# A change to a kernel

A Trainium2 kernel in raw Bass. Each change is traced through the code before it is run; then its result is given, and at the end why.

## The inputs

From the reference program:

~~~python
D_MODEL = 1024
BATCH = 1
SEQ = 1024
DEPTH = 1
PLE_DIM = 256
EPS = 1e-6
N_HEADS = 8
QK_NOPE = 64
QK_ROPE = 32
QK_HEAD = QK_NOPE + QK_ROPE
V_HEAD = 64
Q_LORA = 256
KV_LORA = 128
ROPE_THETA = 10000.0
Q_BLOCK = 128
ATTN_WIDTH = N_HEADS * V_HEAD
POOL_WINDOWS = (2, 4, 8, 16)
POOL_GROUPS = 4
POOL_WIDTH = 512
POOL_GROUP_DIM = POOL_WIDTH // POOL_GROUPS
N_EXPERTS = 32
TOP_K = 4
D_EXPERT = 1024
SWIGLU_ALPHA = 1.702
SWIGLU_LIMIT = 7.0
EXPERT_BLOCK = 128
IN_SPLITS = (Q_LORA, Q_LORA + KV_LORA, Q_LORA + KV_LORA + QK_ROPE,
             Q_LORA + KV_LORA + QK_ROPE + POOL_WIDTH)
IN_PROJ_WIDTH = Q_LORA + KV_LORA + QK_ROPE + POOL_WIDTH + 2 * D_MODEL
kernel_name = "hybrid_mla_pool_moe_ple_block"
~~~

The reference program's inputs, by name, type and shape:

~~~text
x: float32 [1, 1024, 1024]
p: float32 [1, 1, 1024, 256]
positions: int32 [1, 1024]
g_mix: float32 [1, 1024]
w_in: float32 [1, 1024, 2976]
g_q_lat: float32 [1, 256]
w_q_b: float32 [1, 256, 768]
g_kv_lat: float32 [1, 128]
w_kv_b: float32 [1, 128, 1024]
g_q_head: float32 [1, 96]
g_k_nope: float32 [1, 64]
g_k_rope: float32 [1, 32]
w_pool: float32 [1, 4, 128, 128]
pool_scale: float32 [1, 512]
w_attn_out: float32 [1, 512, 1024]
w_pool_out: float32 [1, 512, 1024]
w_o: float32 [1, 1024, 1024]
g_ffn: float32 [1, 1024]
w_router: float32 [1, 1024, 32]
b_router: float32 [1, 32]
w_gate_up: float32 [1, 32, 1024, 2048]
b_gate_up: float32 [1, 32, 2048]
w_down: float32 [1, 32, 1024, 1024]
b_down: float32 [1, 32, 1024]
g_ple: float32 [1, 1024]
w_ple_gate: float32 [1, 1024, 1024]
w_ple: float32 [1, 256, 1024]
~~~

## The kernel

This version passes the check below. Parts that the changes do not touch are left out, as marked.

~~~python
from contextlib import ExitStack
import numpy as np
import concourse.bass as bass
from concourse import mybir
ALU = mybir.AluOpType
ACT = mybir.ActivationFunctionType
AX = mybir.AxisListType
F32 = mybir.dt.float32
BF16 = mybir.dt.bfloat16
I32 = mybir.dt.int32
U32 = mybir.dt.uint32
P = 128
EPS = 1e-6
ROPE_THETA = 10000.0
SWIGLU_ALPHA = 1.702
SWIGLU_LIMIT = 7.0
TOP_K = 4
POOL_WINDOWS = (2, 4, 8, 16)
NEG = -1e30
BANK = 512
WIDTHS = (160, 156, 152, 148, 144, 140, 136, 132, 128)
WIDTH = WIDTHS[0]
ITEM_ROWS = 64
WARM = 40
ITEM_FIELDS = 3 + len(WIDTHS)
# ... lines 26 to 39 left out
def pair_loop(eng, tiles, body, first=0):
# ... lines 41 to 43 left out
def view(arena, start, *dims):
    flat = arena[:, start:start + int(np.prod(dims))]
    if len(dims) == 1:
        return flat
    names = "abc"[:len(dims)]
    return flat.rearrange(
        f"p ({' '.join(names)}) -> p {' '.join(names)}", **{n: d for n, d in zip(names, dims)})
def build(nc, x, p, positions, g_mix, w_in, g_q_lat, w_q_b, g_kv_lat, w_kv_b, g_q_head, g_k_nope,
          g_k_rope, w_pool, pool_scale, w_attn_out, w_pool_out, w_o, g_ffn, w_router, b_router,
          w_gate_up, b_gate_up, w_down, b_down, g_ple, w_ple_gate, w_ple, out):
    S, D = x.shape[1:]
    T = S // P
    K = D // P
# ... lines 57 to 61 left out
    V = w_kv_b.shape[2] // H - NOPE
    LAT = QL + KL + ROPE
    G, C = w_pool.shape[1:3]
# ... lines 65 to 67 left out
    E = w_router.shape[2]
    FF = w_down.shape[2]
    KF = FF // P
# ... lines 71 to 76 left out
    ROWS = S * TOP_K
# ... lines 78 to 84 left out
    y_dram = nc.dram_tensor("expert_rows", [S * TOP_K + WIDTH, D], F32).ap()
    item_dram = nc.dram_tensor("items", [ITEM_ROWS, ITEM_FIELDS], I32).ap()
    with ExitStack() as top:
        def sb(name, shape, dt=F32, ctx=top):
            return ctx.enter_context(nc.sbuf_tensor(name, shape, dt))
        arena_w = sb("arena_w", [P, 3 * 8192])
        arena_h = sb("arena_h", [P, 8192])
        arena_m = sb("arena_m", [P, 8192])
        arena_a = sb("arena_a", [P, 8192])
        ident = sb("ident", [P, P])
# ... lines 95 to 100 left out
        items = sb("items_row", [1, ITEM_ROWS * ITEM_FIELDS], I32)
        bias_gu = sb("bias_gu", [P, E * 2 * KF])
        bias_dn = sb("bias_dn", [P, E * K])
        pairs = [top.enter_context(nc.psum_tensor(f"banks{2 * i}", [P, 2 * BANK], F32)) for i in range(4)]
        banks = [pairs[i // 2][:, i % 2 * BANK:(i % 2 + 1) * BANK] for i in range(8)]
        always = top.enter_context(nc.semaphore("always"))
        def wait_value(eng, sem, value):
            if not isinstance(value, int):
                value = eng.to_reg(value)
                eng.wait_ge(always, 1)
            eng.wait_ge(sem, value)
# ... lines 112 to 123 left out
        gate_first = [[view(arena_w, spare_w + 6144 + BANK * (2 * n + j), BANK) for j in (0, 1)] for n in (0, 1)]
# ... lines 125 to 134 left out
        KH = K // 2
# ... lines 136 to 142 left out
            def sem(n):
                if n not in sems:
                    sems[n] = ctx.enter_context(nc.semaphore(f"{name}_{n}"))
                return sems[n]
# ... lines 147 to 204 left out
        def front():
            ctx, sem = stage("front")
            PAD = POOL_WINDOWS[-1]
            with ctx:
# ... lines 209 to 230 left out
                TW = PAD + P
# ... lines 232 to 292 left out
                                           base=0, pattern=[[-1, P]], channel_multiplier=1).then_inc(sem("ident"), 1)
# ... lines 294 to 420 left out
                        pe.wait_ge(sem("ident"), 1)
# ... lines 422 to 452 left out
                        def gates(n, j, blocks=range(K)):
                            if n == 0 and j == 0:
                                pe.wait_ge(sem("w_gates"), 32)
                            if n == 1 and j == 0:
                                pe.wait_ge(sem("k_tmp"), T)
                                pe.wait_ge(sem("v_kept"), T)
                            if n == 1 and j == 1:
                                pe.wait_ge(sem("gate_read"), 2)
                            for k in blocks:
                                m = pe.matmul(GATES[n][j][:, :], wg_first[j][:, k, :], hT[:, k, n * BANK:(n + 1) * BANK],
                                              start=(k == 0), stop=(k == K - 1))
                            if K - 1 in blocks:
                                m.then_inc(sem("gates_psum"), 1)
# ... lines 466 to 568 left out
                        act.activation(bias_gu[:, :], BL[:, :], ACT.Copy).then_inc(sem("bias_gu"), 1)
# ... lines 570 to 577 left out
                            act.wait_ge(sem("gates_psum"), order)
# ... lines 579 to 727 left out
                        dve.wait_ge(sem("gates_psum"), 4)
# ... lines 729 to 873 left out
        def merge():
            ctx, sem = stage("merge")
            with ctx:
                WB = 0
# ... lines 878 to 889 left out
                with nc.Block() as block:
# ... lines 891 to 918 left out
                    def _(pe):
                        def column(c, b):
                            def product(bank, w, src, start=True, stop=True):
                                for k in range(KH):
                                    m = pe.matmul(bank[:, :], w[:, k, :], src[:, k, :], start=(start and k == 0), stop=(stop and k == KH - 1),
                                                  skip_group_check=True)
                                m.then_inc(sem("prod"), 1)
                            wait_value(pe, sem(f"w{b}"), 32 * c + 32 * b)
                            wait_value(pe, sem("sig"), 4 * c)
                            wait_value(pe, sem("sums"), 5 * c)
# ... lines 929 to 931 left out
                                pe.wait_ge(sem("halves"), 4)
# ... lines 933 to 937 left out
                            wait_value(pe, sem("sums"), 5 * c + 2)
                            product(G2, wgp[b][:, KH:K, :], s4, start=False)
                            wait_value(pe, sem("sums"), 5 * c + 3)
                            product(G3, t4, a22, start=False)
                            for n in (0, 1):
                                half = slice(n * BANK, (n + 1) * BANK)
# ... lines 944 to 968 left out
                    def _(act):
                        def column(c, b):
                            wait_value(act, sem("prod"), 7 * c - 6)
                            wait_value(act, sem("sums"), 5 * c)
                            act.activation(u2, G0[:, :], ACT.Copy).then_inc(sem("p1"), 1)
                            wait_value(act, sem("prod"), 7 * c - 2)
# ... lines 975 to 977 left out
                                wait_value(act, sem("sums"), 5 * c + (3 + j))
# ... lines 979 to 986 left out
                    def _(dve):
# ... lines 988 to 992 left out
                            wait_value(dve, sem("prod"), 7 * c - 5)
                            dve.tensor_tensor(u2, G1[:, :], u2, ALU.add).then_inc(sem("sums"), 1)
                            wait_value(dve, sem("prod"), 7 * c - 4)
                            wait_value(dve, sem("sums"), 5 * c + 1)
                            dve.tensor_tensor(sig[1][1], G2[:, :], u2, ALU.add).then_inc(sem("sums"), 1)
                            wait_value(dve, sem("prod"), 7 * c - 3)
                            wait_value(dve, sem("sums"), 5 * c + 2)
                            dve.tensor_tensor(sig[1][1], G3[:, :], sig[1][1], ALU.add).then_inc(sem("sums"), 1)
                            wait_value(dve, sem("prod"), 7 * c - 1)
                            dve.tensor_tensor(sig[0][1], G2[:, :], u2, ALU.add).then_inc(sem("sums"), 1)
                            wait_value(dve, sem("prod"), 7 * c)
                            dve.tensor_tensor(sig[1][0], G3[:, :], u2, ALU.add).then_inc(sem("sums"), 1)
# ... lines 1005 to 1009 left out
                        dve.sem_inc(sem("sums"), 5)
                        dve.tensor_tensor(s1, a21, a22, ALU.add).then_inc(sem("halves"), 1)
                        dve.wait_ge(sem("halves"), 1)
                        dve.tensor_tensor(s2, s1, a11, ALU.subtract).then_inc(sem("halves"), 1)
                        dve.tensor_tensor(s3, a11, a21, ALU.subtract).then_inc(sem("halves"), 1)
# ... lines 1015 to 1020 left out
                                dve.wait_ge(sem("halves"), 3)
                                dve.tensor_tensor(s4, a12, s2, ALU.subtract).then_inc(sem("halves"), 1)
# ... lines 1023 to 1027 left out
                    def _(pool):
                        def differences(c, b):
                            wait_value(pool, sem(f"w{b}"), 32 * c + 32 * b)
                            if not (isinstance(c, int) and c == 1):
                                wait_value(pool, sem("prod"), 7 * c - 7)
                            b11, b21 = wga[b][:, 0:KH, :], wga[b][:, KH:K, :]
                            b12, b22 = wgp[b][:, 0:KH, :], wgp[b][:, KH:K, :]
# ... lines 1035 to 1055 left out
        CW = 4 * P
        CT = CW // P
        CH = FF // CW
        wg = [view(arena_w, 2 * K * CW * c, K, CW) for c in range(CH)]
        wu = [view(arena_w, 2 * K * CW * c + K * CW, K, CW) for c in range(CH)]
        wd = view(arena_w, 2 * K * FF, KF, D)
        w_gu_here = [top.enter_context(nc.semaphore(f"w_gu{c}")) for c in range(CH)]
# ... lines 1063 to 1068 left out
        REST = WIDTH - P
        xg = view(arena_a, 0, D)
# ... lines 1071 to 1076 left out
        rows_listed, rows_here, rows_split = (top.enter_context(nc.semaphore(n)) for n in ("rows_listed", "rows_here", "rows_split"))
# ... lines 1078 to 1088 left out
        part = view(arena_h, 5130, 1)
# ... lines 1090 to 1096 left out
        def route():
            ctx, sem = stage("route")
            with ctx:
# ... lines 1100 to 1122 left out
                with nc.Block() as block:
                    @block.sync
                    def _(sp):
# ... lines 1126 to 1135 left out
                            sp.dma_start(x1_dram[n * P:(n + 1) * P, :], x1[b]).then_inc(sem("stored"), 16)
                            sp.dma_start(h2_dram[n * P:(n + 1) * P, :], h2[b]).then_inc(sem("stored"), 16)
                            sp.wait_ge(sem("stored"), 32 * n + 32)
# ... lines 1139 to 1142 left out
                    def _(pool):
# ... lines 1144 to 1182 left out
                        pool.wait_ge(sem("stored"), 32 * T)
# ... lines 1184 to 1187 left out
                    def _(pe):
# ... lines 1189 to 1231 left out
                        for j in (0, 1):
                            pe.matmul(LG[:, 2 * E + j:2 * E + j + 1], found[:, j * P:(j + 1) * P], one, start=True, stop=True,
                                      skip_group_check=True).then_inc(sem("first_psum"), 1)
# ... lines 1235 to 1237 left out
                    def _(act):
# ... lines 1239 to 1257 left out
                    def _(dve):
                        done = [0]
# ... lines 1260 to 1268 left out
                        def norm(n, b):
# ... lines 1270 to 1272 left out
                            for j in (0, 1):
                                half = slice(j * BANK, (j + 1) * BANK)
# ... lines 1275 to 1347 left out
        def experts():
            ctx, sem = stage("ex")
            with ctx:
                y_a = view(arena_a, 2 * D, D)
                y_b = view(arena_a, 3 * D, 2, P)
                xT = view(arena_a, 4 * D, K, WIDTH)
                actT = view(arena_a, 4 * D + K * WIDTH, KF, WIDTH)
                gc, sg, gs = ([view(arena_m, WIDTH * (2 * j + b), WIDTH) for b in (0, 1)] for j in range(3))
                uc = [view(arena_m, WIDTH * (8 + j), WIDTH) for j in range(3)]
                bias = view(arena_m, 11 * WIDTH, 3 * K)
# ... lines 1358 to 1363 left out
                NW = len(WIDTHS)
                lo = view(arena_h, 6084, 1)
                bounds = view(arena_h, 6128, NW)
                ranked = view(arena_h, 6096, E)
                wider = view(arena_a, 7168 + 3 * P, NW, E)
                key, cls, oh, first, shift_e, nit = (view(arena_a, 7840 + E * j, E) for j in range(6))
                ahead, items_ahead = (view(arena_h, at, E, E) for at in (6144, 7168))
                oh_all = view(arena_h, 6144, T * TOP_K, E)
                fields = view(arena_h, 6016, ITEM_FIELDS)
                fields_i = view(arena_h, 6032, ITEM_FIELDS).bitcast(I32)
                yT = view(arena_m, 12 * WIDTH, K, P)
                yR = view(arena_m, 12 * WIDTH + K * P, K, REST)
                GU, TX, DN, YA, YB = banks[0:3], banks[3], banks[4:6], banks[6], banks[7]
                x_rest, x_bank = YB, (TX, YA)
# ... lines 1378 to 1383 stand in the diff
                    return eng.value_load(items[0:1, bass.ds(where, 1)], min_val=lo, max_val=hi)
                def first_narrow(eng):
                    return field(eng, 0, 3 + NARROW, NARROW + 2, E + S * TOP_K // WIDTH)
                def n_items(eng):
                    return field(eng, 0, 2 + len(WIDTHS), E, E + S * TOP_K // WIDTH)
                with nc.Block() as block:
                    @block.sync
                    def _(sp):
                        def load(i, is_narrow=False):
                            e = field(sp, i, 0, 0, E - 1)
                            for c in range(CH):
                                wait_value(sp, sem("gu_psum"), KF * i + (CT * c + CT))
                                load_gate_up(sp, e, c)
                            wait_value(sp, sem("dn_psum"), K * i)
                            load_down(sp, e)
                            if is_narrow:
                                wait_value(sp, sem("y_kept"), 3 * i + 3)
                                sp.dma_start(bias_row, b_down[0][bass.ds(e, 1)].partition_broadcast(P).rearrange("p o d -> p (o d)")).then_inc(sem("bias_row"), 16)
# ... lines 1402 to 1408 left out
                        sp.sem_inc(sem("bias_row"), 32)
# ... lines 1410 to 1414 left out
                        narrow = first_narrow(sp)
                        with sp.Fori(2, narrow) as i:
                            load(i)
                            sp.sem_inc(sem("bias_row"), 16)
                        with sp.Fori(narrow, n_items(sp)) as i:
                            load(i, True)
                        wait_value(sp, sem("bias_row"), 16 * n_items(sp))
                        sp.wait_ge(sem("ple"), 64)
                    @block.gpsimd
                    def _(pool):
# ... lines 1425 to 1433 left out
                            wait_value(pool, sem("x_psum"), 2 * i + 2)
# ... lines 1435 to 1437 left out
                    def _(pe):
                        def turn_x(i, rest):
                            wait_value(pe, rows_here, 32 * i + 32)
                            if not isinstance(i, int):
                                wait_value(pe, sem("y_kept"), 3 * i)
                            if rest:
                                for h in (0, 1):
                                    pe.transpose(x_rest[:, h * P:(h + 1) * P], xq[:, h * P:(h + 1) * P], ident[:, :])
                            for j, bank in enumerate(x_bank):
                                for h in range(4):
                                    d = 4 * j + h
                                    m = pe.transpose(bank[:, h * P:(h + 1) * P], xg[:, d * P:(d + 1) * P], ident[:, :])
                                m.then_inc(sem("x_psum"), 1)
                        def gate_up(i, width, during=nothing, pending=True):
                            wait_value(pe, sem("xT_first"), 2 * i + 2)
                            wait_value(pe, sem("xT_last"), i + 1)
                            for f in range(KF):
                                during(f, 0)
                                c, at = f // CT, (f % CT) * P
                                if f % CT == 0:
                                    wait_value(pe, w_gu_here[c], 32 * i + 32)
                                if f >= 3:
                                    wait_value(pe, sem("gu_read"), KF * i + (f - 2))
                                for w, to in ((wg, 0), (wu, WIDTH)):
                                    for k in range(K):
                                        m = pe.matmul(GU[f % 3][:, to:to + width], w[c][:, k, at:at + P], xT[:, k, 0:width],
                                                      start=(k == 0), stop=(k == K - 1), skip_group_check=True)
                                m.then_inc(sem("gu_psum"), 1)
                                if f == 0 and pending:
                                    turn_y(K * i, K - 1, True)
                        def down(i, width, during=nothing):
                            def part(d, k):
                                return pe.matmul(DN[d % 2][:, 0:width], wd[:, k, d * P:(d + 1) * P], actT[:, k, 0:width],
                                                 start=(k == 0), stop=(k == KF - 1), skip_group_check=True)
# ... lines 1472 to 1477 left out
                            wait_value(pe, sem("act"), KF * i + KF)
                            part(0, KF - 1).then_inc(sem("dn_psum"), 1)
                            for k in range(KF // 2, KF):
                                m = part(1, k)
                            m.then_inc(sem("dn_psum"), 1)
                            wait_value(pe, sem("xT_last"), i + 2)
                            turn_y(K * i + 1, 0, width > P)
                            for d in range(2, K):
                                during(d, 1)
                                wait_value(pe, sem("yT"), K * i + d)
                                for k in range(KF):
                                    m = part(d, k)
                                m.then_inc(sem("dn_psum"), 1)
                                if d == 5:
                                    wait_value(pe, sem("y_kept"), 3 * i + 4)
# ... lines 1493 to 1513 stand in the diff
                            if rest and d % 4 == 3:
                                h = d // 4
                                pe.transpose(YB[:, h * P:(h + 1) * P], yR[:, 4 * h:4 * h + 4, :].rearrange("p k t -> p (k t)"), ident[:, :])
                            pe.transpose(YA[:, at], yT[:, d, :], ident[:, :]).then_inc(sem("y_psum"), 1)
                        def item(i, width):
                            gate_up(i, width)
                            turn_x(i + 1, width > P)
                            down(i, width)
                        bounds = []
# ... lines 1523 to 1528 left out
                        pe.sem_inc(sem("gu_psum"), KF)
                        turn_x(0, True)
                        gate_up(0, WIDTH, read_bound)
                        turn_x(1, True)
                        down(0, WIDTH, read_bound)
                        n = bounds[-1]
                        for first, end, width in zip([1] + bounds[:-2], bounds[:-1], WIDTHS):
# ... lines 1536 to 1549 stand in the diff
                                m = pe.transpose(bank[:, j * P:(j + 1) * P], p_rows[:, 4 * half + j, k * P:(k + 1) * P], ident[:, :])
                            m.then_inc(sem("p_psum"), 1)
                        pe.wait_ge(sem("pT"), KP)
                        embed(pe, 0, (GU[0], GU[1]))
                    @block.scalar
                    def _(act):
                        def keep_x(i):
                            wait_value(act, sem("x_psum"), 2 * i + 1)
                            act.activation(xT[:, 0:4, 0:P], TX[:, :].rearrange("p (k t) -> p k t", t=P), ACT.Copy).then_inc(sem("xT_first"), 1)
                            if isinstance(i, int) and i == 0:
                                act.wait_ge(sem("x_psum"), 2)
# ... lines 1561 to 1577 stand in the diff
                                at = slice(half * BANK, (half + 1) * BANK)
                                act.activation(y_a[:, at], YA[:, :], ACT.Copy).then_inc(sem("y_kept"), 1)
                            act.activation(y_b.rearrange("p h c -> p (h c)"), YB[:, 0:2 * P], ACT.Copy).then_inc(sem("y_kept"), 1)
                            row = 0 if isinstance(i, int) else field(act, i, 2, 0, ROWS)
                            wait_value(act, sem("y_kept"), 3 * i + 6)
                            act.dma_start(y_dram[bass.ds(row, P), :], y_a).then_inc(sem("stored"), 16)
                            for h in (0, 1):
                                to = y_dram[bass.ds(row + P, REST), h * BANK:(h + 1) * BANK]
                                act.dma_start(to.rearrange("r (j c) -> j r c", c=P), y_b[:, h, :]).then_inc(sem("stored"), 16)
                        act.wait_ge(sem("shifted"), 1)
                        act.activation(expo, expo, ACT.Exp).then_inc(sem("expo"), 1)
                        act.sem_inc(sem("stored"), 48)
                        act.sem_inc(sem("y_kept"), 3)
                        keep_x(0)
                        expert_item(0)
                        act.wait_ge(sem("table"), 32)
# ... lines 1594 to 1601 stand in the diff
                        def keep_x(i):
                            wait_value(dve, sem("x_psum"), 2 * i + 2)
                            dve.tensor_copy(xT[:, 4:8, 0:P], x_bank[1][:, :].rearrange("p (k t) -> p k t", t=P)).then_inc(sem("xT_last"), 1)
                        done = [0]
                        def then(instruction):
                            instruction.then_inc(sem("chain"), 1)
                            done[0] += 1
                            dve.wait_ge(sem("chain"), done[0])
# ... lines 1610 to 1644 left out
                        def gates_and_rows():
                            dve.wait_ge(sem("expo"), 1)
                            then(dve.tensor_reduce(esum, expo, AX.X, ALU.add))
                            then(dve.reciprocal(ersum, esum))
                            then(dve.tensor_tensor(gates_all[:, :, :], expo, ersum.unsqueeze(2).broadcast_to([P, T, TOP_K]), ALU.mult))
                            then(dve.tensor_tensor(shift_e, row_e, start_e, ALU.subtract))
                            then(dve.tensor_tensor(oh_all, iota_e[:, :].unsqueeze(1).broadcast_to([P, T * TOP_K, E]),
                                                   e_all.rearrange("p t k -> p (t k)").unsqueeze(2).broadcast_to([P, T * TOP_K, E]), ALU.is_equal))
                            then(dve.tensor_tensor(oh_all, oh_all, shift_e.unsqueeze(1).broadcast_to([P, T * TOP_K, E]), ALU.mult))
# ... lines 1654 to 1660 stand in the diff
                            dve.tensor_copy(bias[:, 2 * KF:2 * KF + K], bias_dn[:, bass.ds(e * K, K)]).then_inc(sem("bias"), 1)
                            wait_value(dve, sem("bias"), i + 1)
                            def swiglu(f):
                                wait_value(dve, sem("sg"), KF * i + (f + 1))
                                dve.tensor_tensor(gs[f % 2], gc[f % 2], sg[f % 2], ALU.mult).then_inc(sem("gs"), 1)
                                wait_value(dve, sem("gs"), KF * i + (f + 1))
                                dve.scalar_tensor_tensor(actT[:, f, :], uc[f % 3], 1.0 - SWIGLU_LIMIT, gs[f % 2], ALU.max, ALU.mult).then_inc(sem("act"), 1)
                            for f in range(KF):
                                wait_value(dve, sem("gu_psum"), KF * i + (f + 1 + KF))
                                bank = GU[f % 3]
                                dve.tensor_scalar(gc[f % 2], bank[:, 0:WIDTH], bias[:, f:f + 1], SWIGLU_LIMIT, ALU.add, ALU.min).then_inc(sem("gc"), 1)
                                dve.tensor_scalar(uc[f % 3], bank[:, WIDTH:2 * WIDTH], bias[:, KF + f:KF + f + 1], 1.0 + SWIGLU_LIMIT,
                                                  ALU.add, ALU.min).then_inc(sem("gu_read"), 1)
                                if f:
# ... lines 1675 to 1688 stand in the diff
                                    wait_value(dve, sem("y_psum"), K * i + 1)
                                dve.tensor_scalar(yR[:, d, :], DN[d % 2][:, P:WIDTH], bias[:, 2 * KF + d:2 * KF + d + 1], None, ALU.add)
                                dve.tensor_scalar(yT[:, d, :], DN[d % 2][:, 0:P], bias[:, 2 * KF + d:2 * KF + d + 1], None, ALU.add
                                                  ).then_inc(sem("yT"), 1)
                            wait_value(dve, sem("yT"), K * i + (K + 1))
                        dve.memset(yR[:, :, :], 0.0)
                        dve.memset(yT[:, :, :], 0.0).then_inc(sem("yT"), 1)
                        dve.tensor_tensor(expo, top_all[:, :, 0:TOP_K], top_all[:, :, 0:1].broadcast_to([P, T, TOP_K]),
                                          ALU.subtract).then_inc(sem("shifted"), 1)
                        item_table()
                        expert_item(0)
                        gates_and_rows()
                        dve.wait_ge(sem("table"), 32)
# ... lines 1702 to 1709 stand in the diff
                            dve.tensor_copy(pT[:, k, half * BANK:(half + 1) * BANK], bank[:, :]).then_inc(sem("pT"), 1)
        def combine():
            ctx, sem = stage("comb")
            with ctx:
                w_gate = view(arena_h, 0, K, D)
                yg = [[view(arena_w, D * (4 * b + j), D) for j in range(TOP_K)] for b in (0, 1)]
                x1, xn, outt, xnT_flat = ([view(arena_w, D * (8 + 2 * j + b), D) for b in (0, 1)] for j in range(4))
# ... lines 1717 to 1724 left out
                halves = [slice(j * BANK, (j + 1) * BANK) for j in (0, 1)]
# ... lines 1726 to 1729 left out
                def gate_into(n, j, part):
                    bank = gate_banks[n % 2][j] if j < 2 else gate_banks[(n + 1) % 2][0]
                    return bank[:, 0:part.stop - part.start]
                xnT = [view(arena_w, D * (14 + b), K, P) for b in (0, 1)]
                with nc.Block() as block:
                    @block.sync
                    def _(sp):
# ... lines 1737 to 1753 left out
                    def _(pool):
# ... lines 1755 to 1765 left out
                    def _(dve):
                        def sum_rows(n):
# ... lines 1768 to 1771 left out
                            for j in range(TOP_K):
                                last = j == TOP_K - 1
                                dve.wait_ge(sem(f"y{b}_{j}"), 16 * (n // 2 + 1))
                                if j:
                                    dve.wait_ge(sem("part"), 3 * n + j)
                                dve.scalar_tensor_tensor(x2[n % 3], yg[b][j], gts[b][:, j:j + 1], x1[b] if j == 0 else x2[n % 3],
                                                         ALU.mult, ALU.add).then_inc(sem("summed" if last else "part"), 1)
                        def scale(n):
# ... lines 1780 to 1794 left out
                                dve.tensor_tensor(outt[b][:, part], emb[:, n, part], sig[:, part], ALU.mult).then_inc(sem("gated"), 1)
                                dve.wait_ge(sem("gated"), 2 * n + j + 1)
# ... lines 1797 to 1811 left out
                    def _(act):
# ... lines 1813 to 1849 left out
                    def _(pe):
# ... lines 1851 to 1862 left out
                        def gate(n, j):
                            part = pieces(n)[j]
# ... lines 1865 to 1913 left out
~~~

## The check

Each version is built for the chip and then run in the instruction-level simulator with its race detector on. The run must end, and the outputs must be finite and agree with the reference within bounds. A version can fail by a data race, a semaphore race, a deadlock, NaN or inf, wrong values, a read of memory that it has not written, or a refusal by the build. The simulator fills memory that was never written with NaN and refuses most reads of bytes that still belong to an earlier tile.

## Change 1, to the kernel above

~~~diff
--- before.py
+++ after.py
@@ -1378,6 +1378,26 @@
                 bias_row = view(arena_a, 6656, D)
                 halves = [slice(j * BANK, (j + 1) * BANK) for j in (0, 1)]
                 NARROW = len(WIDTHS) - 2
+                TH = P // 2
+                KH = K // 2
+                QB = CW // 2
+                more = sb("ex_more", [P, 3 * QB], ctx=ctx)
+                x11, x12, x21, x22 = (xT[:, k:k + KH, t:t + TH] for t in (0, TH) for k in (0, KH))
+                sum1, sum2, sum3 = (view(arena_a, 1280 + KH * TH * q, KH, TH) for q in range(3))
+                sum4 = view(arena_a, 3328, KH, TH)
+                wsum = view(arena_m, 1920, KH, CW)
+                own_banks = [[bank[:, h * QB:(h + 1) * QB] for bank in (banks[c], YA, banks[2]) for h in (0, 1)] for c in range(CH)]
+                both, up_first = more[:, 0:QB], more[:, QB:2 * QB]
+                gate_last, up_last, gate_first = more[:, 2 * QB:3 * QB], view(arena_a, 3584, QB), view(arena_a, 3840, QB)
+                gate_t, up_t0, up_t1 = (bank[:, :].rearrange("p (j u h t) -> p j u h t", j=2, u=2, h=2) for bank in (YB, banks[0], banks[1]))
+                up_t = (up_t0, up_t1)
+                gate_b, sig_b, up_b = ([view(arena_m, 2 * P * (2 * q + b), 2 * P) for b in (0, 1)] for q in range(3))
+                GATED_LIMIT = float(SWIGLU_LIMIT / (1.0 + np.exp(-SWIGLU_ALPHA * SWIGLU_LIMIT)))
+                def row_item(narrow, j):
+                    return nc.s_assert_within(narrow + j, 1, E + S * TOP_K // WIDTH,
+                                              skip_runtime_bounds_check_because="j stays below the number of items less narrow")
+                def quarters(c):
+                    return wg[c][:, 0:KH, :], wu[c][:, 0:KH, :], wg[c][:, KH:K, :], wu[c][:, KH:K, :]
                 p_bank = (TX, GU[2], YA, YB)
                 def field(eng, i, f, lo, hi):
                     where = i * ITEM_FIELDS + f
@@ -1493,21 +1513,72 @@
                                 if d == 4:
                                     wait_value(pe, sem("xT_first"), 2 * i + 4)
                                 turn_y(K * i + d, d - 1, width > P)
+                        def gate_up_rows(i, j):
+                            def product(at, x, w, start=True, stop=True, last=False):
+                                for k in range(KH):
+                                    for h in (0, 1):
+                                        m = pe.matmul(at[h * TH:(h + 1) * TH, :], x[:, k, :], w[:, k, h * QB:(h + 1) * QB],
+                                                      start=(start and k == 0), stop=(stop and k == KH - 1), skip_group_check=True)
+                                if last:
+                                    m.then_inc(sem("gu_psum"), CT)
+                                else:
+                                    m.then_inc(sem("prod"), 1)
+                            for c in range(CH):
+                                b11, b12, b21, b22 = quarters(c)
+                                p12, p4, p3, p6, p5, p7 = own_banks[c]
+                                wait_value(pe, w_gu_here[c], 32 * i + 32)
+                                product(p12, x11, b11, stop=False)
+                                if c:
+                                    wait_value(pe, sem("gated"), 6 * j + 3)
+                                else:
+                                    wait_value(pe, sem("y_kept"), 3 * i + 3)
+                                    wait_value(pe, sem("x_sums"), 4 * j + 4)
+                                product(p3, sum4, b22)
+                                wait_value(pe, sem("first_kept"), 4 * j + (2 * c + 1))
+                                product(p12, x12, b21, start=False)
+                                if c:
+                                    turn_gates(j, 0)
+                                wait_value(pe, sem("w_sums"), 8 * j + (4 * c + 1))
+                                product(p5, sum1, wsum)
+                                wait_value(pe, sem("w_sums"), 8 * j + (4 * c + 2))
+                                product(p7, sum3, b12)
+                                wait_value(pe, sem("w_sums"), 8 * j + (4 * c + 3))
+                                product(p6, sum2, b11)
+                                wait_value(pe, sem("w_sums"), 8 * j + (4 * c + 4))
+                                wait_value(pe, sem("first_kept"), 4 * j + (2 * c + 2))
+                                product(p4, x22, b21, last=True)
+                        def turn_gates(j, c):
+                            wait_value(pe, sem("gated"), 6 * j + (3 * c + 3))
+                            wait_value(pe, sem("first_kept"), 4 * j + (2 * c + 2))
+                            if c:
+                                wait_value(pe, sem("up_b"), 4 * j + 2)
+                            for bank, rows in ((YB, (gate_first, gate_last)), (banks[c], (up_first, up_last))):
+                                for q in (0, 1):
+                                    for u in (0, 1):
+                                        m = pe.transpose(bank[:, (2 * q + u) * P:(2 * q + u + 1) * P], rows[u][:, q * P:(q + 1) * P], ident[:, :])
+                            m.then_inc(sem("gates_psum"), 1)
+                        def turn_x_rows(i, j):
+                            wait_value(pe, rows_here, 32 * i + 32)
+                            for half, bank in enumerate(x_bank):
+                                if half:
+                                    wait_value(pe, sem("gated"), 6 * j + 6)
+                                for h in range(4):
+                                    d = 4 * half + h
+                                    m = pe.transpose(bank[:, h * P:(h + 1) * P], xg[:, d * P:(d + 1) * P], ident[:, :])
+                                m.then_inc(sem("x_psum"), 1)
                         def down_rows(i):
                             def part(j, k):
                                 return pe.matmul(DN[j][:, :], actT[:, k, 0:P], wd[:, k, halves[j]], start=(k == 0), stop=(k == KF - 1))
                             wait_value(pe, w_dn_here, 16 * i + 16)
-                            wait_value(pe, sem("y_kept"), 3 * i + 3)
-                            for k in range(KF - 1):
-                                wait_value(pe, sem("act"), KF * i + (k + 1))
-                                part(0, k)
-                            for k in range(KF // 2):
-                                part(1, k)
-                            wait_value(pe, sem("act"), KF * i + KF)
-                            part(0, KF - 1).then_inc(sem("dn_psum"), K // 2)
-                            for k in range(KF // 2, KF):
-                                m = part(1, k)
-                            m.then_inc(sem("dn_psum"), K // 2)
+                            for c in range(CH):
+                                for j in (0, 1):
+                                    for q in (0, 1):
+                                        if j == 0:
+                                            wait_value(pe, sem("act"), KF * i + (CT * c + 2 * q + 2))
+                                        for k in (CT * c + q, CT * c + 2 + q):
+                                            m = part(j, k)
+                                    if c == CH - 1:
+                                        m.then_inc(sem("dn_psum"), K // 2)
                         def turn_y(before, d, rest):
                             wait_value(pe, sem("yT"), before + 1)
                             at = slice((d % 4) * P, (d % 4 + 1) * P)
@@ -1536,14 +1607,15 @@
                             with pe.Fori(first, end) as i:
                                 item(i, width)
                         turn_y(K * bounds[NARROW], K - 1, True)
-                        with pe.Fori(bounds[NARROW], n) as i:
-                            gate_up(i, P, pending=False)
-                            turn_x(i + 1, False)
+                        with pe.Fori(0, n - bounds[NARROW]) as j:
+                            i = row_item(bounds[NARROW], j)
+                            gate_up_rows(i, j)
+                            turn_x_rows(i + 1, j)
+                            turn_gates(j, 1)
                             down_rows(i)
                         pe.wait_ge(sem("ple"), 64)
                         wait_value(pe, sem("xT_first"), 2 * n + 2)
                         wait_value(pe, sem("xT_last"), n + 1)
-                        wait_value(pe, sem("gu_read"), KF * n)
                         for q, bank in enumerate(p_bank):
                             half, k = q // 2, q % 2
                             for j in range(4):
@@ -1561,17 +1633,49 @@
                                 act.activation(xT[:, 4:8, 0:P], x_bank[1][:, :].rearrange("p (k t) -> p k t", t=P), ACT.Copy).then_inc(sem("xT_last"), 1)
                             act.activation(xT[:, :, P:WIDTH].rearrange("p (j h) r -> p h j r", h=2),
                                            x_rest[:, 0:2 * P].rearrange("p (h j r) -> p h j r", h=2, r=REST), ACT.Copy).then_inc(sem("xT_first"), 1)
-                        def expert_item(i, is_narrow=False):
+                        def rows_item(i, j):
+                            def keep_sum(c):
+                                wait_value(act, sem("prod"), 12 * j + (6 * c + 1))
+                                if c:
+                                    wait_value(act, sem("sums"), 6 * j + 3)
+                                act.activation(both, own_banks[c][0], ACT.Copy).then_inc(sem("first_kept"), 1)
+                            def keep_first(c):
+                                wait_value(act, sem("prod"), 12 * j + (6 * c + 3))
+                                act.activation(gate_first, own_banks[c][0], ACT.Copy).then_inc(sem("first_kept"), 1)
+                            def gates(c):
+                                wait_value(act, sem("gates_psum"), 2 * j + (c + 1))
+                                for q in (0, 1):
+                                    for h in (0, 1):
+                                        f = CT * c + 2 * h + q
+                                        act.activation(gate_b[q][:, h * P:(h + 1) * P].rearrange("p (u t) -> p u t", u=2), gate_t[:, q, :, h, :],
+                                                       ACT.Identity, bias=bias[:, f:f + 1]).then_inc(sem("gate_b"), 1)
+                                    wait_value(act, sem("gate_b"), 8 * j + (4 * c + 2 * q + 2))
+                                    act.activation(sig_b[q], gate_b[q], ACT.Sigmoid, scale=SWIGLU_ALPHA).then_inc(sem("sig_b"), 1)
+                                    for h in (0, 1):
+                                        f = KF + CT * c + 2 * h + q
+                                        m = act.activation(up_b[q][:, h * P:(h + 1) * P].rearrange("p (u t) -> p u t", u=2), up_t[c][:, q, :, h, :],
+                                                           ACT.Identity, bias=bias[:, f:f + 1])
+                                    m.then_inc(sem("up_b"), 1)
+                            wait_value(act, sem("bias"), i + 1)
+                            keep_sum(0)
+                            keep_first(0)
+                            keep_sum(1)
+                            gates(0)
+                            keep_first(1)
+                            wait_value(act, sem("x_psum"), 2 * i + 3)
+                            act.activation(xT[:, 0:4, 0:P], TX[:, :].rearrange("p (k t) -> p k t", t=P), ACT.Copy).then_inc(sem("xT_first"), 2)
+                            wait_value(act, sem("x_psum"), 2 * i + 4)
+                            act.activation(xT[:, 4:8, 0:P], YA[:, :].rearrange("p (k t) -> p k t", t=P), ACT.Copy).then_inc(sem("xT_last"), 1)
+                            gates(1)
+                            row = field(act, i, 2, 0, ROWS)
+                            wait_value(act, sem("y_kept"), 3 * i + 6)
+                            for lo, hi in ((0, 48), (48, 96), (96, P)):
+                                act.dma_start(y_dram[bass.ds(row + lo, hi - lo), :], y_a[lo:hi, :]).then_inc(sem("stored"), 16)
+                        def expert_item(i):
                             for f in range(KF):
                                 wait_value(act, sem("gc"), KF * i + (f + 1))
                                 act.activation(sg[f % 2], gc[f % 2], ACT.Sigmoid, scale=SWIGLU_ALPHA).then_inc(sem("sg"), 1)
                             keep_x(i + 1)
-                            if is_narrow:
-                                row = field(act, i, 2, 0, ROWS)
-                                wait_value(act, sem("y_kept"), 3 * i + 6)
-                                for lo, hi in ((0, 48), (48, 96), (96, P)):
-                                    act.dma_start(y_dram[bass.ds(row + lo, hi - lo), :], y_a[lo:hi, :]).then_inc(sem("stored"), 16)
-                                return
                             wait_value(act, sem("stored"), 48 * i + 48)
                             for half in (0, 1):
                                 wait_value(act, sem("y_psum"), K * i + (4 * half + 5))
@@ -1594,8 +1698,8 @@
                         narrow, n = first_narrow(act), n_items(act)
                         with act.Fori(1, narrow) as i:
                             expert_item(i)
-                        with act.Fori(narrow, n) as i:
-                            expert_item(i, True)
+                        with act.Fori(0, n - narrow) as j:
+                            rows_item(row_item(narrow, j), j)
                         wait_value(act, sem("stored"), 48 * n + 48)
                     @block.vector
                     def _(dve):
@@ -1654,7 +1758,82 @@
                             then(dve.tensor_reduce(row_all.rearrange("p t k -> p (t k)"), oh_all, AX.X, ALU.add))
                             then(dve.tensor_tensor(row_all, row_all, slot_all, ALU.add))
                             dve.tensor_copy(dest_all[:, :, :], row_all).then_inc(sem("dests"), 1)
-                        def expert_item(i, is_narrow=False):
+                        def sum_x(i, j):
+                            wait_value(dve, sem("xT_first"), 2 * i + 2)
+                            wait_value(dve, sem("xT_last"), i + 1)
+                            dve.tensor_tensor(sum1, x21, x22, ALU.add).then_inc(sem("x_sums"), 1)
+                            dve.tensor_tensor(sum3, x11, x21, ALU.subtract).then_inc(sem("x_sums"), 1)
+                            wait_value(dve, sem("x_sums"), 4 * j + 1)
+                            dve.tensor_tensor(sum2, sum1, x11, ALU.subtract).then_inc(sem("x_sums"), 1)
+                            wait_value(dve, sem("x_sums"), 4 * j + 3)
+                            dve.tensor_tensor(sum4, x12, sum2, ALU.subtract).then_inc(sem("x_sums"), 1)
+                        def rows_item(i, j):
+                            def sum_w(c, first, last):
+                                b11, b12, b21, b22 = quarters(c)
+                                if first == 0:
+                                    wait_value(dve, w_gu_here[c], 32 * i + 32)
+                                    if c:
+                                        wait_value(dve, sem("prod"), 12 * j + 4)
+                                    dve.tensor_tensor(wsum, b12, b11, ALU.subtract).then_inc(sem("w_sums"), 1)
+                                if first <= 1 < last:
+                                    wait_value(dve, sem("w_sums"), 8 * j + (4 * c + 1))
+                                    dve.tensor_tensor(b12, b22, b12, ALU.subtract).then_inc(sem("w_sums"), 1)
+                                if first <= 2 < last:
+                                    wait_value(dve, sem("prod"), 12 * j + (6 * c + 1))
+                                    wait_value(dve, sem("w_sums"), 8 * j + (4 * c + 2))
+                                    dve.tensor_tensor(b11, b12, b11, ALU.add).then_inc(sem("w_sums"), 1)
+                                if last == 4:
+                                    wait_value(dve, sem("prod"), 12 * j + (6 * c + 3))
+                                    wait_value(dve, sem("w_sums"), 8 * j + (4 * c + 3))
+                                    dve.tensor_tensor(b21, b21, b11, ALU.subtract).then_inc(sem("w_sums"), 1)
+                            def sum_products(c):
+                                _, p4, p3, p6, p5, p7 = own_banks[c]
+                                wait_value(dve, sem("first_kept"), 4 * j + (2 * c + 1))
+                                wait_value(dve, sem("prod"), 12 * j + (6 * c + 6))
+                                dve.tensor_tensor(both, p6, both, ALU.add).then_inc(sem("sums"), 1)
+                                if c:
+                                    wait_value(dve, sem("gates_psum"), 2 * j + 1)
+                                wait_value(dve, sem("sums"), 6 * j + (3 * c + 1))
+                                dve.tensor_tensor(gate_last, p7, both, ALU.add).then_inc(sem("sums"), 1)
+                                dve.tensor_tensor(up_first, p5, both, ALU.add).then_inc(sem("sums"), 1)
+                                wait_value(dve, sem("sums"), 6 * j + (3 * c + 2))
+                                dve.tensor_tensor(up_last, p5, gate_last, ALU.add).then_inc(sem("gated"), 1)
+                                wait_value(dve, sem("sums"), 6 * j + (3 * c + 3))
+                                dve.tensor_tensor(up_first, p3, up_first, ALU.add).then_inc(sem("gated"), 1)
+                                wait_value(dve, sem("gu_psum"), KF * i + (CT * c + CT + KF))
+                                wait_value(dve, sem("gated"), 6 * j + (3 * c + 1))
+                                dve.tensor_tensor(gate_last, p4, gate_last, ALU.add).then_inc(sem("gated"), 1)
+                            def swiglu(c, q):
+                                done = 4 * c + 2 * q
+                                wait_value(dve, sem("sig_b"), 4 * j + (2 * c + q + 1))
+                                dve.tensor_tensor(gate_b[q], gate_b[q], sig_b[q], ALU.mult).then_inc(sem("gs_rows"), 1)
+                                wait_value(dve, sem("up_b"), 4 * j + (2 * c + q + 1))
+                                dve.tensor_scalar(up_b[q], up_b[q], 1.0 + SWIGLU_LIMIT, 1.0 - SWIGLU_LIMIT, ALU.min, ALU.max).then_inc(sem("gs_rows"), 1)
+                                wait_value(dve, sem("gs_rows"), 8 * j + (done + 2))
+                                to = actT[:, CT * c:CT * c + CT, 0:P].rearrange("p (h j) t -> p j h t", h=2)[:, q]
+                                dve.scalar_tensor_tensor(to, gate_b[q].rearrange("p (h t) -> p h t", h=2), GATED_LIMIT,
+                                                         up_b[q].rearrange("p (h t) -> p h t", h=2), ALU.min, ALU.mult).then_inc(sem("act"), 2)
+                            e = field(dve, i, 0, 0, E - 1)
+                            sum_w(0, 0, 2)
+                            dve.tensor_copy(bias[:, 0:KF], bias_gu[:, bass.ds(e * (2 * KF), KF)])
+                            dve.tensor_scalar(bias[:, KF:2 * KF], bias_gu[:, bass.ds(e * (2 * KF) + KF, KF)], 1.0, None, ALU.add).then_inc(sem("bias"), 1)
+                            sum_w(0, 2, 4)
+                            sum_w(1, 0, 1)
+                            sum_products(0)
+                            sum_w(1, 1, 4)
+                            swiglu(0, 0)
+                            swiglu(0, 1)
+                            sum_products(1)
+                            sum_x(i + 1, j + 1)
+                            swiglu(1, 0)
+                            swiglu(1, 1)
+                            wait_value(dve, sem("bias_row"), 16 * i + 16)
+                            wait_value(dve, sem("stored"), 48 * i + 48)
+                            for half in (0, 1):
+                                wait_value(dve, sem("dn_psum"), K * i + K // 2 * (half + 1))
+                                dve.tensor_tensor(y_a[:, halves[half]], DN[half][:, :], bias_row[:, halves[half]], ALU.add).then_inc(sem("y_kept"), 1 + half)
+                            wait_value(dve, sem("y_kept"), 3 * i + 6)
+                        def expert_item(i):
                             e = 0 if isinstance(i, int) else field(dve, i, 0, 0, E - 1)
                             dve.tensor_copy(bias[:, 0:KF], bias_gu[:, bass.ds(e * (2 * KF), KF)])
                             dve.tensor_scalar(bias[:, KF:2 * KF], bias_gu[:, bass.ds(e * (2 * KF) + KF, KF)], 1.0, None, ALU.add)
@@ -1675,14 +1854,6 @@
                                     swiglu(f - 1)
                             swiglu(KF - 1)
                             keep_x(i + 1)
-                            if is_narrow:
-                                wait_value(dve, sem("bias_row"), 16 * i + 16)
-                                wait_value(dve, sem("stored"), 48 * i + 48)
-                                for j in (0, 1):
-                                    wait_value(dve, sem("dn_psum"), K * i + K // 2 * (j + 1))
-                                    dve.tensor_tensor(y_a[:, halves[j]], DN[j][:, :], bias_row[:, halves[j]], ALU.add).then_inc(sem("y_kept"), 1 + j)
-                                wait_value(dve, sem("y_kept"), 3 * i + 6)
-                                return
                             for d in range(K):
                                 wait_value(dve, sem("dn_psum"), K * i + (d + 1))
                                 if d == 0:
@@ -1702,8 +1873,10 @@
                         narrow, n = first_narrow(dve), n_items(dve)
                         with dve.Fori(1, narrow) as i:
                             expert_item(i)
-                        with dve.Fori(narrow, n) as i:
-                            expert_item(i, True)
+                        wait_value(dve, sem("y_psum"), K * narrow + 1)
+                        sum_x(narrow, 0)
+                        with dve.Fori(0, n - narrow) as j:
+                            rows_item(row_item(narrow, j), j)
                         for q, bank in enumerate(p_bank):
                             half, k = q // 2, q % 2
                             dve.wait_ge(sem("p_psum"), q + 1)
~~~

### Trace

1. Hunks in order.
 - Setup: new `more` (768 fp32 columns), sums in `arena_a`, `wsum` in `arena_m`, product halves in `banks[c]`, YA and `banks[2]`, and `gate_t`/`up_t` over YB and banks 0 and 1.
 - PE: `gate_up_rows`, `turn_gates`, `turn_x_rows`; `down_rows` reordered and its `y_kept` wait dropped.
 - PE narrow loop: counts from 0; the final `gu_read` wait is dropped.
 - ACT: `rows_item` replaces the narrow branch. Its loop changes.
 - DVE: `sum_x` and a new `rows_item`; the narrow branch is removed; a `y_psum` wait is added before the loop.

2. Places. KH=4, TH=64, QB=256, CT=4, CH=2.
 - `arena_a`: sum1..3 take 1280..2048, y_a 2048..3072, y_b 3072..3328, sum4 3328..3584, up_last 3584..3840, gate_first 3840..4096, xT 4096..5376, actT 5376..6656, bias_row 6656..7680. No printed overlap.
 - `arena_m`: the `gate_b`, `sig_b`, `up_b` group takes 0..1536 and `bias` 1760..1784. `wsum` takes 1920..3968, over yT (1920..2944) and yR (2944..3200).
 - Views on left-out lines cannot be judged. `more` adds 3072 bytes per partition; the printed arenas take 196608 bytes and the whole total cannot be formed.

3. Can `wsum` overwrite yT or yR before the last transposes? Wide items give 8·narrow `y_psum` increments, and the last `turn_y(K * bounds[NARROW], K - 1, True)` makes 8·narrow+1. DVE waits `y_psum, K * narrow + 1` first. The yR transpose precedes it on PE, and the Trainium skill states that matmuls complete in program order. Closed.

4. Algebra. T1=b12−b11; b12 becomes T3=b22−b12; b11 becomes T2=T3+b11; b21 becomes b21−T2, which is −T4. S1=x21+x22, S2=S1−x11, S3=x11−x21, S4=x12−S2. The sums give gate_first=P1+P2, gate_last=P1+P6+P7−P4, up_first=P1+P6+P5+P3, up_last=P1+P6+P7+P5. This is the Winograd form, with the sign carried in p4. It is right.

5. Are weights overwritten too early? `prod` counts p12 (1), p3 (2), p12 second (3), p5 (4), p7 (5), p6 (6) per c, so 12 per trip. b11 is rewritten after 6c+1, b21 after 6c+3, and `wsum` for c=1 after 4. For the next trip's c=0 DVE has already waited for 12j+12 in `sum_products(1)`. PE waits `w_sums` 4c+1 to 4c+4 for p5, p7, p6, p4. SP reloads a chunk after `gu_psum`, which p4 raises by 4 after all those edits. Closed.

6. Accumulation bits. p12 is left open while p3 writes YA, so nothing clears `banks[c]`. p4 starts in `banks[c]` only after the second p12 product. The Trainium skill says a first matmul clears bits of its bank and quadrants, not data, so finished p12 and p3 survive. The two h halves are partitions 0-63 and 64-127, in separate quadrants. Sound.

7. Bank conflicts. ACT reads p12 in `keep_sum`; PE waits `first_kept` 2c+1 before adding there and 2c+2 before p4. DVE reads YA and bank 2 for c=0, and PE waits `gated` 6j+3 before p3 of c=1. `turn_gates(j,0)` writes YB and bank 0 after `gated` 3 and `first_kept` 2; for c=1 it adds `up_b` 4j+2, after ACT's c=0 reads of YB. `turn_x_rows` enters YA after `gated` 6j+6. At j+1, p3 waits `x_sums`, behind `xT_last`. Bank 0 and bank 1 at j+1 follow `act` KF, whose producers waited `up_b` 4j+4. Closed.

8. The first p12 product has no xT wait. Is x11 written? For j=0 the last wide `down` waited `xT_last` i+2 and `xT_first` 2i+4, with i=narrow−1. For later j, `down_rows` waits `act` 8i+8, and DVE's `swiglu(1, ...)` comes after `sum_x(i+1, j+1)`, which waited both xT semaphores. Ordered.

9. Transposed layout. Rows hold partition (h,t) and column (q, feature); the transposed block is (j u h t) with j=q. `f = CT*c + 2*h + q` agrees with actT's `(h j)` split and with down's k = 4c+q and 4c+2+q. start falls on k=0, issued first, and stop on k=7, issued last. Clamping after the gate is equivalent: g·sigmoid rises near 7, and `min` with GATED_LIMIT gives the value at 7. Up clips to −6..8 with the 1 already in bias. Correct.

10. Scratch reuse. `both` is rewritten by `keep_sum(1)` after `sums` 6j+3, when both readers are done. gate_first is rewritten after ACT has waited `gates_psum` 2j+1. gate_last, up_first and up_last are rewritten after DVE's wait on `gates_psum` 2j+1. ACT's gate_b writes for c=1 wait for `gates_psum` 2j+2, behind `gated` 6, itself behind `swiglu(0,1)` on DVE. `bias` is rewritten after `up_b` 4j+4 was seen. Closed.

11. Deadlock, trip j=0. DVE makes T1, T3 and bias; ACT takes bias and `prod` 1, raising `first_kept` 1; PE reaches `prod` 3; DVE makes T2 and −T4; ACT raises `first_kept` 2; PE ends c=0. PE issues p12 of c=1 (`prod` 7); DVE runs `sum_products(0)` to `gated` 3; ACT `keep_sum(1)` frees PE's second p12, then `turn_gates(j,0)`. ACT's `gates(0)` feeds `swiglu(0,*)`, and `keep_first(1)` feeds p4. `gated` 6 frees the second x half, ACT copies it, `turn_gates(j,1)` follows, and `sum_x` then `swiglu(1,*)` raise `act` to 8i+8. No cycle. Middle and last trips shift the same counts; row i+1=n is turned as before.

12. Removed waits. `y_kept` 3i+3 now stands in `gate_up_rows` before p3, covering DN, YA and YB. The final `gu_read` on GU[2] is replaced by `act`, which follows DVE's reads; with no narrow items the last wide `down` waited `act`. Mixed incrementers of `xT_last` and `y_kept` are separated: ACT's first row increment follows DVE's work on that item, and DVE's first `y_kept` follows PE's wait for 3i+3.

13. Operands. Each DVE add has at most one PSUM input, PSUM writes are fp32, and output partitions start at 0 or 64. `s_assert_within` on an expression and its register use depend on the builder and show no printed fault.

14. The forecast is a pass. The riskiest new access is the in-place weight rewrite with `wsum` over yT, closed by `dve, sem("y_psum"), K * narrow + 1` and the `prod` waits. What remains open is unseen arena views and the SBUF total.

Verdict before the run: it passes the check (chance of passing: 77 in 100).

### Result

The version passed the check. It also gave the right result on a Trainium2 chip.

## Why change 1 passed

A near version failed with a data race:

~~~text
RaceCondition: Single-core race (core 0)
WRITE(arena_w) without proper synchronization with prior op READ(arena_w) which is PE instruction #5977, but this WRITE is only synchronized with PE instructions through #5960. The current op is SDMA packets on HWDGE queue of SP (qSPDynamicHW) engines 0,1,2,3,4,5,6,7,8,9,10,11,12,13,14,15 (#181 on engine 0).
Prior Instruction I-8446 :  PE Matmult wait:S[ex_w_sums]>=R[PE_tmp_8442] out=[dt.float32@banks6_set+256:[[1024, 64], [1, 256]]] in=[dt.float32@arena_w_set:[[24576, 128], [1, 256]], dt.float32@arena_a_set+1536:[[8192, 128], [1, 64]]] start_tensor_calc=True stop_tensor_calc=False tile_size=(128, 64) tile_position=(0, 0) 
[cut]
~~~

From that version to this one (the hunks that bear on the fault; 5 others are left out):

~~~diff
--- before.py
+++ after.py
@@ -1515,10 +1515,13 @@
                                 turn_y(K * i + d, d - 1, width > P)
                         def gate_up_rows(i, j):
-                            def product(at, x, w, start=True, stop=True):
+                            def product(at, x, w, start=True, stop=True, last=False):
                                 for k in range(KH):
                                     for h in (0, 1):
                                         m = pe.matmul(at[h * TH:(h + 1) * TH, :], x[:, k, :], w[:, k, h * QB:(h + 1) * QB],
                                                       start=(start and k == 0), stop=(stop and k == KH - 1), skip_group_check=True)
-                                m.then_inc(sem("prod"), 1)
+                                if last:
+                                    m.then_inc(sem("gu_psum"), CT)
+                                else:
+                                    m.then_inc(sem("prod"), 1)
                             for c in range(CH):
                                 b11, b12, b21, b22 = quarters(c)
@@ -1544,6 +1547,5 @@
                                 wait_value(pe, sem("w_sums"), 8 * j + (4 * c + 4))
                                 wait_value(pe, sem("first_kept"), 4 * j + (2 * c + 2))
-                                product(p4, x22, b21)
-                                pe.sem_inc(sem("gu_psum"), CT)
+                                product(p4, x22, b21, last=True)
                         def turn_gates(j, c):
                             wait_value(pe, sem("gated"), 6 * j + (3 * c + 3))
~~~

The easiest place to break is the reload of gate/up weights over chunks that the PE still reads. In `load`, SP waits `sem("gu_psum"), KF * i + (CT * c + CT)` and then calls `load_gate_up`, which overwrites `wg[c]` and `wu[c]` in `arena_w`. In this version the final product of each chunk carries the increment itself: `m.then_inc(sem("gu_psum"), CT)` on the last p4 matmul. That matmul completes after all earlier ones of the chunk, since the Trainium skill's TensorE page says matmuls complete in program order, so the count proves every read of the chunk done.

The near version put the signal on a separate `pe.sem_inc(sem("gu_psum"), CT)` after `product(p4, x22, b21)`. The skill's PSUM page says an increment on a sequencer instruction can fire while the matmul is in flight. The message agrees: the SP DMA's write to `arena_w` was synchronized with PE only through #5960, while the read was #5977. The named matmul waits on `ex_w_sums`, writes `banks6_set+256` (the upper half of YA) and reads `arena_a_set+1536` (`sum2`) and the start of `arena_w`, which is `product(p6, sum2, b11)` of c=0 at its first k, 17 instructions later than #5960. In this version DVE waits for p4 on `gu_psum`, and `prod` falls from 14 to 12 per trip.

The trace in hindsight. Step 5 decided it: "SP reloads a chunk after `gu_psum`, which p4 raises by 4 after all those edits", though it named the DVE edits, and not the PE reads that the near version raced with. It did not state that the increment sits on the matmul rather than on a separate instruction, which is the point that decides. The counts recheck: `prod` gives 6 per chunk, 12 per trip; p12, p3, p12, p5, p7, p6. Step 2's "No printed overlap" is too wide: `bias_row` (6656..7680) shares 7552..7680 with the printed `wider`, on lines that the change leaves as they were. Steps 2 and 14 left open the unseen arena views and the SBUF total, and step 13 the builder's handling of `s_assert_within`; the pass settles those for the simulator and build, and the chip run gave the right result.

To carry over. When a semaphore releases a buffer for a DMA reload, check that the increment is attached to the last matmul reading the buffer or to a later matmul, not to a separate sequencer increment behind it with no wait or drain between, and recount every wait on any semaphore that lost or gained increments.
